# A change to a kernel

A Trainium2 kernel in raw Bass. Each change is traced through the code before it is run; then its result is given, and at the end why.

## The inputs

From the reference program:

~~~python
D_MODEL = 1024
BATCH = 1
SEQ = 512
DEPTH = 1
DEC_BATCH = 8
DEC_SEQ = 4
PAST_LEN = 256
PAGE_SIZE = 128
HEAD_DIM = 64
H_A = 4
DSA_PAIRS = ((128, 1), (512, 4), (2048, 16))
H_B_GROUP = 2
H_B = H_B_GROUP * len(DSA_PAIRS)
H_C = 6
W_A = H_A * HEAD_DIM
W_B = H_B * HEAD_DIM
W_C = H_C * HEAD_DIM
N_BRANCH = 3
MLSTM_CHUNK = 64
FORGET_BIAS = 3.0
MOBA_BLOCK = 256
MOBA_TOPK = 3
MOBA_QCHUNK = 64
REL_BUCKETS = 32
REL_MAX_DIST = 2048
D_FF = ((8 * D_MODEL + 3 * 256 - 1) // (3 * 256)) * 256
SPLIT_SIZES = (W_A, W_A, W_A, W_A, H_A, H_A, W_B, W_B, W_B, W_C, W_C, W_C, N_BRANCH * D_MODEL)
N_IN = sum(SPLIT_SIZES)
SPLIT_IDX = [int(i) for i in np.cumsum(SPLIT_SIZES)[:-1]]
EPS = 1e-6
kernel_name = 'hybrid_mlstm_dilated_moba_decoder_step'
~~~

The reference program's inputs, by name, type and shape:

~~~text
x_prompt: float32 [1, 512, 1024]
x_sample: float32 [8, 4, 1024]
state_mlstm_C: float32 [1, 8, 4, 64, 64]
state_mlstm_n: float32 [1, 8, 4, 64]
state_mlstm_m: float32 [1, 8, 4]
cache_dsa_kv1: float32 [1, 8, 128, 2, 2, 64]
cache_dsa_kv2: float32 [1, 8, 256, 2, 2, 64]
cache_dsa_kv3: float32 [1, 8, 256, 2, 2, 64]
cache_moba_k: float32 [1, 20, 128, 6, 64]
cache_moba_v: float32 [1, 20, 128, 6, 64]
page_table: int32 [8, 2]
norm_mix: float32 [1, 1024]
w_in: float32 [1, 1024, 6408]
b_if: float32 [1, 8]
mlstm_gain: float32 [1, 256]
rel_bias: float32 [32, 12]
w_br_a: float32 [1, 256, 1024]
w_br_b: float32 [1, 384, 1024]
w_br_c: float32 [1, 384, 1024]
w_out: float32 [1, 1024, 1024]
norm_ffn: float32 [1, 1024]
w_gate_up: float32 [1, 1024, 5632]
w_down: float32 [1, 2816, 1024]
norm_final: float32 [1024]
~~~

## The kernel

This version passes the check below. Parts that the changes do not touch are left out, as marked.

~~~python
from contextlib import ExitStack
import numpy as np
import concourse.bass as bass
from concourse import mybir
ALU = mybir.AluOpType
ACT = mybir.ActivationFunctionType
AXX = mybir.AxisListType.X
F32 = mybir.dt.float32
F32R = mybir.dt.float32r
P = 128
D = 1024
KD = D // P
TP, NB, TB = 512, 8, 4
TS = NB * TB
T = TP + TS
# ... lines 16 to 65 left out
C_ID, C_CM, C_SM, C_BM = 0, 128, 256, 288
# ... lines 67 to 92 left out
        self.eng, self.sem, self.n = eng, sem, 0
# ... lines 94 to 112 left out
def build(nc, I, O, X):
    with ExitStack() as ctx:
# ... lines 115 to 117 left out
        ctx.enter_context(nc.sbuf_tensor("whole", [P, (top - low) // 4 - 16], F32))
        sems = {}
        def sem(name):
            if name not in sems:
                sems[name] = ctx.enter_context(nc.semaphore(name))
            return sems[name]
# ... lines 124 to 135 left out
        ident = con[:, C_ID:C_ID + P]
# ... lines 137 to 161 left out
        qT = Map(a_q)("qT", [P, 8, T])
# ... lines 163 to 178 left out
        PTs = m("PTs", [P, 2, TP])
# ... lines 180 to 232 left out
        ring = [Map(a_v)("ring0", [P, 16, P]), Map(a_v + 8192)("ring1", [P, 16, P]),
                Map(a_v + 16384)("ring2", [P, 16, P]), Map(a_s)("ring3", [P, 16, P])]
# ... lines 235 to 250 left out
        acc = ctx.enter_context(nc.psum_tensor("acc", [P, 8, 512], F32))
# ... lines 252 to 254 left out
        def rows(w, k0, k1, c0, n):
            return w[k0 * P:k1 * P, c0:c0 + n].rearrange("(k p) n -> p k n", p=P)
# ... lines 257 to 288 left out
        for j in range(0, KD, 2):
            for k0, k1 in DOWN:
                add_load([(0, 0, rows(w_dn, k0, k1, j * P, 256))], k1 - k0)
# ... lines 292 to 294 left out
        for n, (parts, _) in enumerate(loads):
# ... lines 296 to 300 left out
        holder, before = {}, {}
# ... lines 302 to 311 left out
        for w in range(n_all):
            sum_at[w] = n_sum
            g = []
            if info.get(w, ("",))[0] == "br":
                for k0, k1 in ((0, 2), (2, 5), (5, 8)):
                    for half in range(2):
                        g.append(allot(w) + (True, True, half, k0, k1))
# ... lines 319 to 330 left out
        def raw_block(w):
            load, kts, ncol, off = blocks[w]
            v = raw[:, load % 3, 0:kts * ncol].rearrange("p (k n) -> p k n", n=ncol)
            return v[:, :, off:off + P]
        def split_block(t, w):
            return t[:, w % 2, 0:blocks[w][1] * P].rearrange("p (k n) -> p k n", n=P)
        def load_weights(sp, n):
            parts, ncol = loads[n]
            if n >= 3:
                sp.wait_ge(w_lo_done, last_block[n - 3] + 1)
            for k0, c0, src in parts:
                k, mcol = src.shape[1], src.shape[2]
                dst = raw[:, n % 3, k0 * ncol:(k0 + k) * ncol].rearrange("p (k n) -> p k n", n=ncol)
                sp.dma_start(dst[:, :, c0:c0 + mcol], src).then_inc(w_loaded[n % 3], 16)
# ... lines 345 to 354 left out
        def products(pe, side, w, x_hi, x_lo, kx=0, part=None, late=False):
# ... lines 356 to 359 left out
            for place, ((idx, bank, first, last, half, k0, k1), k) in enumerate(order):
                if k == k0 and first and before[idx] is not None:
# ... lines 362 to 365 left out
                for c, (a, b) in enumerate(((hi, x_hi), (hi, x_lo), (lo, x_hi))):
                    ins = nc.tensor.matmul(acc[:, bank, 0:HALF[half]], a[:, k, :], two(b[:, kx + k, :], half),
                                           start=first and k == k0 and c == 0,
# ... lines 369 to 381 left out
        turns = [w for w, (n, _) in enumerate(kinds) if n[0] in "kv"]
        k_stores = [t for t, w in enumerate(turns) if kinds[w][0] in ("kb", "kc")]
        v_turns = [t for t, w in enumerate(turns) if kinds[w][0][0] == "v"]
# ... lines 385 to 390 left out
        def turned_from(t):
            name, i = kinds[turns[t]]
            return kT[:, Q0[name[1]] + i, :] if name[0] == "k" else v_st[:, v_turns.index(t) % 2, :]
        def token_place(t):
            name, i = kinds[turns[t]]
# ... lines 396 to 405 left out
        def store_tok(pool, t):
            pool.wait_ge(sem("tok_done"), 2 * t + 2)
            prompt, sample = token_place(t)
            name, i = kinds[turns[t]]
            s = 0 if name[0] == "k" else 1
            done = k_stored[k_stores.index(t) % 2] if s == 0 else sem("v_stored")
            if name[1] == "b":
                lw = min((128, 512, 2048)[i], TP)
                dst = o_pkv[i][0, 0].rearrange("(i p) s h d -> p i s (h d)", p=P)[:, :, s, :]
                pool.dma_start(dst, prompt[:, NT - lw // P:NT, :]).then_inc(done, 16)
                n = LW[i]
                dst = o_skv[i][0, :, n - TB:n, s].rearrange("b t h d -> b t (h d)")
                pool.dma_start(dst, sample).then_inc(done, 16)
            else:
                o_p, o_s = ((o_pk, o_sk), (o_pv, o_sv))[s]
                dst = o_p[0, 0].rearrange("(i p) h d -> p i (h d)", p=P)[:, :, P * i:P * (i + 1)]
                pool.dma_start(dst, prompt).then_inc(done, 16)
                dst = o_s[0].rearrange("b t h d -> (b t) (h d)")[:, P * i:P * (i + 1)]
                pool.dma_start(dst, sample).then_inc(done, 16)
        dil = [(i, [2 * g + j for g in range(3)]) for i in range(NT) for j in range(2)]
        units = dil + [(i, [h]) for i in range(NT) for h in range(6, HEADS)]
        ND, NU = len(dil), len(units)
        segs, unit_segs, widths = [], [], []
        for u, (i, heads) in enumerate(units):
            off, mine = 0, []
            for h in heads:
                k0 = max(0, i - 1) if kind_of(h) == 1 else 0
                mine.append(len(segs))
                segs.append((u, i, h, k0, off))
                off += P * (i + 1 - k0)
            unit_segs.append(mine)
# ... lines 437 to 447 stand in the diff
        ring_order = [(what, q) for what in "kv" for q in range(6)]
        ring_in = [sem(f"ring_in{i}") for i in range(4)]
        ring_count = []
        for n, (_, q) in enumerate(ring_order):
            ring_count.append((ring_count[n - 4] if n >= 4 else 0) + (16 if q < 3 else 256))
        def ring_tiles(what, q):
            n = ring_order.index((what, q))
            return ring[n % 4], ring_in[n % 4], ring_count[n]
        def turned_p(half, g, c):
            if half == 0:
                return (2, 5 * HD + HD * g) if c == 2 else (2, HD * (2 * g + c - (g > 0)))
            return (2, HD * g) if c == 2 else (6, HD * (2 * g + c))
        O4_BANK = (7, 5)
        def gated_part(k, c):
            return mt[:, c, :] if c < 2 else sq[:, k % 2, :]
        x_order = (0, 1, NT, 2, 3)
        A_OFF = (0, 512, 896, 1152)
        with nc.Block() as blk:
            @blk.sync
            def _(sp):
                def beside():
                    yield 2.6
                    sp.wait_ge(sem("rstd_done"), 2)
                    for h in range(HA):
                        p = par(h)
                        sp.dma_start(C0n[p:p + HD, :, h // 2, 0:HD], I["state_mlstm_C"][0, :, h].rearrange("b k v -> k b v")).then_inc(sem("st_in"), 16)
                        sp.dma_start(C0n[p:p + HD, :, h // 2, HD], I["state_mlstm_n"][0, :, h].rearrange("b k -> k b"),
                                     allow_slow_non_contiguous=True).then_inc(sem("st_in"), 16)
                    for g in range(3):
                        yield 4 + g
                        n = LW[g]
                        sp.dma_start(o_skv[g][0, :, 0:n - TB].rearrange("b w s h d -> b (w s h d)"),
                                     caches[g][0, :, TB:n].rearrange("b w s h d -> b (w s h d)")).then_inc(sem("moved_up"), 16)
                    yield T_BLK + 1
                    pages = [sp.value_load(I["page_table"][n // 2:n // 2 + 1, n % 2:n % 2 + 1], min_val=0, max_val=19)
                             for n in range(16)]
                    when = (0.4, 0.41, 0.42, 0.43, 1.55, 2.05, 2.55, 3.05, 3.55, 4.05, 4.3, 4.5)
                    for n, time in enumerate(when):
                        yield T_SA + time
                        what, q = ring_order[n]
# ... lines 488 to 493 stand in the diff
                            was, qq = ring_order[n - 4]
                            if was == "k":
                                sp.wait_ge(sem("kt_tr"), NB * (qq + 1))
                            else:
                                sp.wait_ge(sem("o4"), qq + 1)
                        s = "kv".index(what)
                        if q < 3:
                            c = NB * LW[q] // P
                            src = caches[q].rearrange("o b (c p) s h d -> p (o b c) s (h d)", p=P)
                            sp.dma_start(ring[n % 4][:, 0:c, :], src[:, :, s, :]).then_inc(ring_in[n % 4], 16)
                        else:
                            cache = I["cache_moba_k"] if what == "k" else I["cache_moba_v"]
                            for m, page in enumerate(pages):
                                src = cache[0, bass.ds(page, 1)].rearrange("o p h d -> p (o h d)")
                                sp.dma_start(ring[n % 4][:, m, :], src[:, P * (q - 3):P * (q - 2)]).then_inc(ring_in[n % 4], 16)
                side = Side(beside())
                sp.dma_start(con[:, C_ID:C_ID + P], X["con"][:, C_ID:C_ID + P]).then_inc(sem("con_in"), 16)
                sp.dma_start(vrow[0:8, :], I["norm_mix"].rearrange("o (k p) -> (o k) p", p=P)).then_inc(sem("vec_in"), 16)
                for i in (0, 1, NT, 2, 3):
                    if i < NT:
                        sp.dma_start(x_tok[:, i, :], I["x_prompt"][0, P * i:P * (i + 1), :]).then_inc(sem(f"x_in{i}"), 16)
                    else:
                        sp.dma_start(x_tok[0:TS, i, :], I["x_sample"].rearrange("b t d -> (b t) d")).then_inc(sem(f"x_in{i}"), 16)
                    if i == 0:
                        sp.dma_start(vrow[8:16, :], I["norm_ffn"].rearrange("o (k p) -> (o k) p", p=P)).then_inc(sem("vec_in"), 16)
                        sp.dma_start(vrow[16:24, :], I["norm_final"].rearrange("(k p) -> k p", p=P)).then_inc(sem("vec_in"), 16)
                        sp.dma_start(vrow[24:26, :], I["mlstm_gain"].rearrange("o (k p) -> (o k) p", p=P)).then_inc(sem("vec_in"), 16)
                    if i == 1:
                        load_weights(sp, 0)
                sp.dma_start(con[:, P:C_W], X["con"][:, P:C_W]).then_inc(sem("masks_in"), 16)
                load_weights(sp, 1)
                sp.dma_start(bif[:, :], I["b_if"].rearrange("o (c h) -> (o h) c", c=2),
                             allow_slow_non_contiguous=True).then_inc(sem("row_in"), 16)
                sp.dma_start(m0_row[:, :], I["state_mlstm_m"].rearrange("o b h -> (o h) b"),
                             allow_slow_non_contiguous=True).then_inc(sem("row_in"), 16)
                sp.dma_start(scan[:, :, :], X["scan"]).then_inc(sem("row_in"), 16)
                sp.dma_start(rowc[:, :], X["rowc"]).then_inc(sem("row_in"), 16)
                sp.dma_start(oh[:, :, :], X["oh"]).then_inc(sem("oh_in"), 16)
                sp.dma_start(rb[0:32, :], I["rel_bias"]).then_inc(sem("oh_in"), 16)
                sp.dma_start(sel4[:, :, :], X["sel4"]).then_inc(sem("sel4_in"), 16)
                for n in range(2, len(loads)):
                    if n >= 3:
                        side.until(last_block[n - 3])
                    load_weights(sp, n)
                for i in range(NT + 1):
                    sp.wait_ge(sem("y_left"), i + 1)
                    sp.wait_ge(sem("y_right"), i + 1)
                    if i < NT:
                        sp.dma_start(o_yp[0, P * i:P * (i + 1), :], o_st[:, i, :]).then_inc(sem("y_stored"), 16)
                    else:
                        sp.dma_start(o_ys.rearrange("b t d -> (b t) d"), o_st[0:TS, i, :]).then_inc(sem("y_stored"), 16)
                sp.wait_ge(sem("moved_up"), 48)
                sp.wait_ge(sem("y_stored"), 16 * (NT + 1))
            @blk.gpsimd
            def _(pool):
# ... lines 549 to 599 left out
                tb = [t for t in range(len(turns)) if kinds[turns[t]][0][1] != "a"]
# ... lines 601 to 614 left out
                pool.wait_ge(sem("s_used"), ND * 3)
# ... lines 616 to 620 left out
                pool.wait_ge(sem("s_used"), len(segs))
# ... lines 622 to 633 left out
                pool.wait_ge(sem("v_stored"), 32 * 6)
# ... lines 635 to 638 left out
            def _(pe):
# ... lines 640 to 661 left out
                def turn():
                    for t, w in enumerate(turns):
                        yield w + 1 + 5 / 16
                        pe.wait_ge(acc_ev, sum_at[w] + 2)
                        if t >= 1:
                            pe.wait_ge(sem("tok_done"), 2 * t)
                        src = turned_from(t)
                        for i in range(NT):
                            ins = nc.tensor.transpose(acc[:, 2, P * i:P * (i + 1)], src[:, P * i:P * (i + 1)], ident)
                        ins.then_inc(sem("tok_tr"), 1)
                        yield w + 1 + 11 / 16
                        pe.wait_ge(sem("tok_done"), 2 * t + 1)
                        nc.tensor.transpose(acc[0:TS, 2, 0:P], src[:, TP:T], ident).then_inc(sem("tok_tr"), 1)
                def mlstm():
                    yield 3.45
                    pe.wait_ge(sem("rows_done"), 2)
                    for i in range(NT):
                        nc.tensor.transpose(acc[:, 3, HA * i:HA * (i + 1)], rA[:, P * i:P * (i + 1)], ident[0:HA, 0:HA])
                        nc.tensor.transpose(acc[:, 3, 16 + HA * i:16 + HA * (i + 1)], m_row[:, P * i:P * (i + 1)], ident[0:HA, 0:HA])
                    nc.tensor.transpose(acc[0:TS, 3, 32:36], rA[:, TP:T], ident[0:HA, 0:HA])
                    nc.tensor.transpose(acc[0:TS, 3, 36:40], m_row[:, TP:T], ident[0:HA, 0:HA])
                    pe.wait_ge(sem("tails_done"), 1)
                    nc.tensor.transpose(acc[0:TS, 3, 40:44], tails[:, 0:TS], ident[0:HA, 0:HA])
                    nc.tensor.transpose(acc[0:TS, 3, 44:48], tails[:, TS:2 * TS], ident[0:HA, 0:HA]).then_inc(sem("bytok_tr"), 1)
# ... lines 686 to 690 left out
                    for h in range(HA):
                        p = par(h)
                        for i in range(NT):
# ... lines 694 to 700 left out
                            nc.tensor.matmul(acc[:, 3 + u % 3, 0:TP - P * i], kT[p:p + HD, h // 2, P * i:P * (i + 1)],
                                             qT[p:p + HD, h // 2, P * i:TP], start=True, stop=True).then_inc(sem("a_s"), 1)
# ... lines 703 to 724 left out
                    for h in (0, 2, 1, 3):
                        p = par(h)
                        ins = nc.tensor.matmul(acc[0:TS, 4, TS * h:TS * (h + 1)], kT[p:p + HD, h // 2, TP:T],
                                               qT[p:p + HD, h // 2, TP:T], start=True, stop=True)
# ... lines 729 to 752 left out
                    for h in range(HA):
                        p = par(h)
                        yield T_MS + 1.95 + 0.5 * h
                        pe.wait_ge(sem("vb_done"), h + 1)
                        if h >= 1:
                            pe.wait_ge(sem("cn_done"), h)
                        for half in range(2):
                            ins = nc.tensor.matmul(acc[p:p + HD, 4 + half, 0:4 * (HD + 1)], kws[:, HD * h:HD * (h + 1)],
                                                   Vb[:, 4 * half:4 * half + 4, :], start=True, stop=True)
                        ins.then_inc(sem("sst_mm"), 1)
                    yield T_MS + 4.85
                    pe.wait_ge(sem("hn_done"), 1)
                    for pr in range(2):
                        for i in range(NT + 1):
                            n = P if i < NT else TS
                            b, c = (3 + 2 * pr, P * i) if i < NT else (4 + 2 * pr, 0)
                            ins = nc.tensor.transpose(acc[:, b, c:c + n], hA[0:n, i, 2 * pr:2 * pr + 2, :].rearrange("p h d -> p (h d)"),
                                                      ident[0:n, 0:n])
                        ins.then_inc(sem("ya_tr"), 1)
                def scores(n):
                    u, i, h, k0, off = segs[n]
                    if n >= 3:
                        pe.wait_ge(sem("s_used"), n - 2)
                    else:
                        pe.wait_ge(sem("ya_done"), 4)
                    p, t = par(h), 2 + h // 2
                    nc.tensor.matmul(acc[:, 3 + n % 3, 0:P * (i + 1 - k0)], qT[p:p + HD, t, P * i:P * (i + 1)],
                                     kT[p:p + HD, t, P * k0:P * (i + 1)], start=True, stop=True).then_inc(sem("s_mm"), 1)
# ... lines 781 to 797 stand in the diff
                                               PTs[:, n % 2, P * k:P * (k + 1)], start=k == 0, stop=k == i - k0)
                    ins.then_inc(sem("o_mm"), 1)
                def attention():
                    for u in range(ND + 1):
                        for c in range(3):
                            if u < ND:
                                yield unit_time(u, (1 + c) / 16)
                                scores(unit_segs[u][c])
                        for c in range(3):
                            if u >= 1:
                                yield T_DIL + u + (5, 8, 12)[c] / 16
# ... lines 809 to 830 stand in the diff
                        g, lo = q % 3, HD * (q // 3)
                        kind = 1 + q if q < 3 else 0
                        w = P * NC4[q]
                        new = acc[lo:lo + HD, 2, TS * g:TS * (g + 1)]
                        rbq = RBs[:, 2 * q:2 * q + 2, :].rearrange("p h n -> p (h n)")
                        nc.tensor.matmul(acc[lo:lo + HD, 3 + g, 0:w], rbq, sel4[:, kind, 2 * P - w:2 * P], start=True, stop=False)
                        nc.tensor.matmul(new.rearrange("p (b t) -> p b t", t=TB), rbq,
                                         sel4[:, kind, 2 * P:2 * P + TB].unsqueeze(1).broadcast_to([P, NB, TB]),
                                         start=True, stop=False)
                        nc.tensor.matmul(new, Qs[:, q, :], kTn[:, q, :], start=False, stop=True).then_inc(sem("new_mm"), 1)
                    def turn_k(n):
                        q, b = divmod(n, NB)
                        if n >= 2:
                            pe.wait_ge(sem("kt_ev"), n - 1)
                        tiles, done, count = ring_tiles("k", q)
                        pe.wait_ge(done, count)
                        for c in range(NC4[q]):
                            ins = nc.tensor.transpose(acc[:, 6 + n % 2, P * c:P * (c + 1)], tiles[:, NC4[q] * b + c, :], ident)
                        ins.then_inc(sem("kt_tr"), 1)
                    yield T_SA + 1
                    pe.wait_ge(sem("o_ev"), len(segs))
                    turn_k(0)
                    for n in range(6 * NB):
                        q, b = divmod(n, NB)
                        yield T_SA + 1 + n / 16
                        if n + 1 < 6 * NB:
                            turn_k(n + 1)
                        pe.wait_ge(sem("kt_ev"), n + 1)
# ... lines 859 to 869 left out
                def sample_outputs():
                    for half in range(2):
                        yield T_SA + (3.65, 4.62)[half]
# ... lines 873 to 887 left out
                        for g in range(3):
                            q = 3 * half + g
                            out = acc[0:HD, O4_BANK[half], P * g:P * (g + 1)]
                            for b in range(NB):
                                yield T_SA + 4.0 + (q + b / NB) / 4
# ... lines 893 to 903 left out
                def sample_turns():
                    for half in range(2):
                        yield T_SA + (5.1, 5.62)[half]
                        pe.wait_ge(sem("osb_ev"), half + 1)
                        for g in range(3):
                            ins = nc.tensor.transpose(acc[:, 3 + half, HD * g:HD * (g + 1)], Osb[:, half, g, :], ident[0:HD, 0:HD])
                        ins.then_inc(sem("ot_tr"), 1)
                def x_turned(n):
# ... lines 912 to 916 left out
                    for k in range(KD):
                        ins = nc.tensor.transpose(acc[:, 2 + 2 * (n % 2) + k // 4, P * (k % 4):P * (k % 4) + rows],
                                                  x_tok[0:rows, i, P * k:P * (k + 1)], ident[0:rows, 0:rows])
# ... lines 920 to 923 left out
                nc.tensor.transpose(acc[:, 7, 0:26], vrow[:, :], ident[0:26, 0:26]).then_inc(sem("v_tr"), 1)
# ... lines 925 to 960 left out
                for i in range(NT + 1):
# ... lines 962 to 965 left out
                    for k in range(KD):
                        ins = nc.tensor.transpose(acc[0:n, 2 * (i % 3) + k // 4, P * (k % 4):P * (k % 4 + 1)],
                                                  xT[:, k, P * i:P * i + n], ident)
                    ins.then_inc(sem("y_tr"), 1)
            @blk.scalar
            def _(act):
                a = Steps(act, sem("act_step"))
                def rstd_rows():
# ... lines 974 to 981 left out
                    nc.scalar.copy(rstd[:, 0:TP], acc[:, 6, :]).then_inc(sem("rstd_done"), 1)
                    nc.scalar.copy(rstd[:, TP:T], acc[:, 7, 64:64 + TS]).then_inc(sem("rstd_done"), 1)
                def bias_rows():
                    for n, kind in enumerate((1, 2, 3, 0)):
# ... lines 986 to 988 left out
                        nc.scalar.copy(tab[0:m, n, 0:512], acc[0:m, b, 0:512]).then_inc(sem("tab_ev"), 1)
                        nc.scalar.copy(tab[0:m, n, 512:REV], acc[0:m, b + 1, 0:REV - 512]).then_inc(sem("tab_ev"), 1)
                def turn():
                    yield 4
                    act.wait_ge(sem("va_one"), 1)
                    for t, w in enumerate(turns):
# ... lines 995 to 1003 left out
                        src, ssrc = acc[:, 2, 0:TP], acc[0:TS, 2, 0:P]
                        if name == "va":
                            src = src.rearrange("p (i h d) -> p i h d", h=2, d=HD)
                            ssrc = ssrc.rearrange("p (h d) -> p h d", d=HD)
                        else:
                            src = src.rearrange("p (i c) -> p i c", c=P)
                        nc.scalar.copy(pr, src).then_inc(sem("tok_done"), 1)
                        yield w + 1 + 13 / 16
                        act.wait_ge(sem("tok_tr"), 2 * t + 2)
                        nc.scalar.copy(sa, ssrc).then_inc(sem("tok_done"), 1)
                def mlstm():
# ... lines 1015 to 1023 left out
                    a.then(nc.scalar.copy(by_tok[:, 0:32], acc[:, 3, 0:32]))
                    a.then(nc.scalar.copy(by_tok[0:TS, 32:48], acc[0:TS, 3, 32:48]))
                    a.then(nc.scalar.activation(e_m[:, 0:16], by_tok[:, 16:32], ACT.Exp, scale=-1.0))
                    nc.scalar.activation(e_m[0:TS, 16:20], by_tok[0:TS, 36:40], ACT.Exp, scale=-1.0).then_inc(sem("bytok_done"), 1)
                    for h in range(HA):
                        yield 4.1 + 0.2 * h
                        act.wait_ge(sem("g_mm"), h + 1)
                        nc.scalar.copy(G[:, h, :], acc[:, 4 + h, :]).then_inc(sem("g_ev"), 1)
# ... lines 1032 to 1037 left out
                        act.wait_ge(sem("w_arg"), u + 1)
                        bias = by_tok[:, HA * i + h:HA * i + h + 1]
                        Wb = W[:, u % 2]
                        if i < NT - 1:
                            nc.scalar.activation(Wb[:, P:TP - P * i], G[:, h, P * (i + 1):TP], ACT.Exp, bias=bias)
                        nc.scalar.activation(Wb[:, 0:P], Wb[:, 0:P], ACT.Exp, bias=bias).then_inc(sem("w_done"), 1)
                    yield T_MS + 0.4
                    act.wait_ge(sem("sw_arg"), 1)
                    for h in range(HA):
                        ins = nc.scalar.activation(W[0:TS, 1, TS * h:TS * (h + 1)], W[0:TS, 1, TS * h:TS * (h + 1)], ACT.Exp,
                                                   bias=by_tok[0:TS, 32 + h:33 + h])
                    ins.then_inc(sem("sw_done"), 1)
                    yield T_MS + 2.1
                    act.wait_ge(acc_ev, sum_at[9])
                    nc.scalar.activation(oaT[:, :, :], oaT[:, :, :], ACT.Sigmoid).then_inc(sem("oa_done"), 1)
                    yield T_MS + 4.1
                    act.wait_ge(sem("rs_arg"), 1)
                    nc.scalar.activation(rs[:, :], rs[:, :], ACT.Sqrt, bias=eps[:, :], scale=1.0 / HD).then_inc(sem("rs_std"), 1)
                def exps(u):
                    act.wait_ge(sem("m_done"), u + 1)
                    if u >= 4:
                        act.wait_ge(sem("p_done"), u - 3)
                    s = scores_in(u)
                    nc.scalar.activation(s, s, ACT.Exp, bias=mx[:, u % 4:u % 4 + 1],
                                         accum_out=dn[:, u % 4:u % 4 + 1]).then_inc(sem("e_done"), 1)
                def turned(n):
                    u, i, h, k0, off = segs[n]
                    act.wait_ge(sem("pt_tr"), n + 1)
# ... lines 1066 to 1072 stand in the diff
                            if u >= 1:
                                yield T_DIL + u + (6, 9, 13)[c] / 16
                                turned(unit_segs[u - 1][c])
                                if c == 0 and u < ND:
                                    exps(u)
# ... lines 1078 to 1091 stand in the diff
                            _, j, r = info[w]
                            yield w + 1.3
                            act.wait_ge(acc_ev, sum_at[w] + 2)
                            nc.scalar.activation(gs[j % 2][:, r, :], gs[j % 2][:, r, :], ACT.Tanh, scale=0.5).then_inc(sem("g_tanh"), 1)
                def sample():
                    for n in range(6 * NB):
                        yield T_SA + 1 + (n - 0.5) / 16
                        act.wait_ge(sem("kt_tr"), n + 1)
                        if n >= 2:
                            act.wait_ge(sem("qk4"), n - 1)
                        w = P * NC4[n // NB]
                        nc.scalar.copy(KTs[:, n % 2, 0:w], acc[:, 6 + n % 2, 0:w]).then_inc(sem("kt_ev"), 1)
                def sample_softmax():
                    for half in range(2):
                        lo = HD * half
                        for g in range(3):
                            yield T_SA + (3.12, 4.2)[half] + 0.065 * g
                            act.wait_ge(sem("mx4"), half + 1)
                            s = S4[lo:lo + HD, g, :]
                            nc.scalar.activation(s, s, ACT.Exp, bias=mx4[lo:lo + HD, g:g + 1],
                                                 accum_out=dn4[lo:lo + HD, g:g + 1]).then_inc(sem("e4"), 1)
                        yield T_SA + (3.75, 4.65)[half]
                        act.wait_ge(sem("pt4"), half + 1)
                        if half == 1:
                            act.wait_ge(sem("o4"), 3)
                        bk, at = turned_p(half, 0, 2)
                        nc.scalar.copy(PTn[:, :, :], acc[0:TS, bk, at:at + 3 * HD].rearrange("p (g n) -> p g n", n=HD)
                                       ).then_inc(sem("ptn_ev"), 1)
                        act.wait_ge(sem("pad_zero"), 1)
                        for g in range(3):
                            q = 3 * half + g
                            yield T_SA + (3.76, 3.77, 4.27, 4.66, 4.8, 5.05)[q]
# ... lines 1124 to 1128 left out
                            nc.scalar.copy(bass.AP(to.tensor, to.offset, [to.ap[0], [TS, n], [2 * HD + TB, NB], [1, TB]]),
                                           acc[:, bk, at:at + n * TS].rearrange("p (x b t) -> p x b t", x=n, t=TB)
                                           ).then_inc(sem("pad_ev"), 1)
                def merge():
# ... lines 1133 to 1135 left out
                    for k in range(8):
# ... lines 1137 to 1139 left out
                        nc.scalar.copy(y_hi[:, k, :], qT[:, k, :]).then_inc(sem("y_hi_done"), 1)
# ... lines 1141 to 1153 left out
                def feed():
# ... lines 1155 to 1159 left out
                    for w in range(n_wout, n_gu):
# ... lines 1161 to 1167 left out
                        else:
                            k = 2 * j + r - 2
                            act.wait_ge(sem("s_done"), k + 1)
                            nc.scalar.copy(s_hi[:, k, :], gx[:, r - 2, :]).then_inc(sem("s_hi_done"), 1)
# ... lines 1172 to 1181 left out
                nc.scalar.copy(vecs[:, :], acc[:, 7, 0:26]).then_inc(sem("vecs_done"), 1)
                def x_copied(m):
# ... lines 1184 to 1187 left out
                    nc.scalar.copy(xT[:, :, P * i:P * i + n].rearrange("p (b k) n -> p b k n", b=2),
# ... lines 1189 to 1211 left out
            def _(dve):
                v = Steps(dve, sem("dve_step"))
                def evac(w, half):
                    if w < n_proj:
                        name, i = kinds[w]
                        idx, src, ready = summed(w, half)
                        dve.wait_ge(mm_done, ready)
                        r = two(rstd, half)
                        if name == "if":
                            v.do(nc.vector.tensor_tensor(two(i_row, half), src[0:HA], r[0:HA], ALU.mult))
                            v.then(nc.vector.tensor_tensor(two(f_row, half), src[32:32 + HA], r[32:32 + HA], ALU.mult))
                            nc.vector.nop().then_inc(acc_ev, 1)
                            return
                        if name[0] == "v":
                            n = v_turns.index(turns.index(w))
# ... lines 1227 to 1231 left out
                        else:
                            dst = (qT if name[0] == "q" else kT)[:, Q0[name[1]] + i, :]
# ... lines 1234 to 1237 left out
                        if name in ("ka", "qb", "qc"):
                            nc.vector.scalar_tensor_tensor(two(dst, half), src, SCALE, r, ALU.mult, ALU.mult).then_inc(acc_ev, 1)
                        else:
                            nc.vector.tensor_tensor(two(dst, half), src, r, ALU.mult).then_inc(acc_ev, 1)
                    elif w < n_merge and info[w][0] == "gate":
                        _, j, r = info[w]
                        idx, src, ready = summed(w, half)
# ... lines 1245 to 1249 left out
                        if w == n_proj and half == 0:
                            dve.wait_ge(sem("tok_tr"), 2 * len(turns) - 2)
                        dve.wait_ge(mm_done, ready)
                        nc.vector.tensor_tensor(two(gs[j % 2][:, r, :], half), src, two(rstd, half), ALU.mult).then_inc(acc_ev, 1)
                    elif w < n_merge:
                        k = info[w][1]
                        g, n = gs[(k // 2) % 2], k % 2
                        for c in ((0,) if half == 0 else (1, 2)):
# ... lines 1258 to 1262 left out
                            for hf in range(2):
                                idx, src, ready = summed(w, 2 * c + hf)
                                dve.wait_ge(mm_done, ready)
                                nc.vector.scalar_tensor_tensor(two(gated_part(k, c), hf), two(g[:, 2 * c + n, :], hf), 1.0, src,
# ... lines 1267 to 1269 left out
                    elif w < n_wout:
                        k = w - n_merge
                        idx, src, ready = summed(w, half)
                        dve.wait_ge(mm_done, ready)
                        nc.vector.tensor_tensor(two(xT[:, k, :], half), src, two(xT[:, k, :], half), ALU.add).then_inc(acc_ev, 1)
# ... lines 1275 to 1279 left out
                    elif w < n_gu:
# ... lines 1281 to 1289 left out
                        idx, src, ready = summed(w, half)
                        dve.wait_ge(mm_done, ready)
                        dst = gx[:, r, :] if r < 2 else sg[:, r - 2, :]
                        nc.vector.tensor_tensor(two(dst, half), src, two(rstd, half), ALU.mult).then_inc(acc_ev, 1)
# ... lines 1294 to 1297 left out
                    else:
# ... lines 1299 to 1302 left out
                        idx, src, ready = summed(w, half)
                        dve.wait_ge(mm_done, ready)
                        nc.vector.tensor_tensor(two(xT[:, k, :], half), src, two(xT[:, k, :], half), ALU.add).then_inc(acc_ev, 1)
# ... lines 1306 to 1320 left out
                def merge():
                    for k in range(8):
                        yield n_proj + (11.75 if k < 4 else 12.02)
                        dve.wait_ge(sem("y_hi_done"), k + 1)
                        nc.vector.tensor_tensor(y_lo[:, k, :], qT[:, k, :], y_hi[:, k, :].bitcast(F32), ALU.subtract).then_inc(sem("y_lo_done"), 1)
# ... lines 1326 to 1332 left out
                def rstd_rows():
# ... lines 1334 to 1336 left out
                    for i in range(NT + 1):
                        nc.vector.tensor_scalar(diag[:, i, :], ident, ssx[:, i:i + 1], None, ALU.mult).then_inc(sem("diag_done"), 1)
                    dve.wait_ge(sem("rstd_done"), 2)
                def mlstm():
# ... lines 1341 to 1422 left out
                    for h in range(HA):
                        p = par(h)
                        at = QpA[p:p + HD, h // 2, 0, 0:1]
                        v.do(nc.vector.tensor_copy(
                            bass.AP(at.tensor, at.offset, [at.ap[0], [TS + TB, NB], [1, TB]]),
                            qT[p:p + HD, h // 2, TP:T].rearrange("p (b t) -> p b t", t=TB)))
# ... lines 1429 to 1494 left out
                    for pr in range(2):
                        dve.wait_ge(sem("ya_tr"), pr + 1)
                        for b, c0, c1 in ((3 + 2 * pr, 0, TP), (4 + 2 * pr, TP, T)):
                            nc.vector.scalar_tensor_tensor(qT[:, pr, c0:c1], acc[:, b, 0:c1 - c0], vecs[:, 24 + pr:25 + pr],
                                                           oaT[:, pr, c0:c1], ALU.mult, ALU.mult).then_inc(sem("ya_done"), 1)
                def biased(u):
                    for n in unit_segs[u]:
                        _, i, h, k0, off = segs[n]
                        w = P * (i + 1 - k0)
                        if n == 0:
                            dve.wait_ge(sem("ttb_in"), 16)
                            dve.wait_ge(sem("a_out"), 160)
                            for b in range(2):
                                dve.wait_ge(sem(f"st_stored{b}"), 16 * HA)
                        if u == ND:
                            dve.wait_ge(sem("ttc_in"), 16)
                        dve.wait_ge(sem("s_mm"), n + 1)
                        if n == unit_segs[u][0]:
                            if u >= ND:
                                dve.wait_ge(sem("pt_tr"), unit_segs[max(u - 5, ND - 1)][-1] + 1)
                            elif u >= 2:
                                dve.wait_ge(sem("pt_tr"), unit_segs[u - 2][-1] + 1)
                        c0 = P * (NT - 1 - i + k0)
                        nc.vector.tensor_tensor(scores_in(u)[:, off:off + w], acc[:, 3 + n % 3, 0:w],
                                                bias_of(h, c0, w), ALU.add).then_inc(sem("s_used"), 1)
                    dve.wait_ge(sem("s_used"), unit_segs[u][-1] + 1)
                    if u >= 4:
                        dve.wait_ge(sem("e_done"), u - 3)
                    nc.vector.tensor_reduce(mx[:, u % 4:u % 4 + 1], scores_in(u), AXX, ALU.max,
                                            negate=True).then_inc(sem("m_done"), 1)
                def normal(u):
                    dve.wait_ge(sem("e_done"), u + 1)
                    v.then(nc.vector.reciprocal(dn[:, u % 4:u % 4 + 1], dn[:, u % 4:u % 4 + 1]))
                    nc.vector.tensor_scalar(scores_in(u), scores_in(u), dn[:, u % 4:u % 4 + 1], None,
                                            ALU.mult).then_inc(sem("p_done"), 1)
                def collect(n):
                    _, i, h, k0, off = segs[n]
# ... lines 1532 to 1537 stand in the diff
                            yield unit_time(u, 4 / 16)
                            biased(u)
                        if u >= 1:
                            yield T_DIL + u + 8 / 16
                            collect(unit_segs[u - 1][0])
                            yield T_DIL + u + 12 / 16
                            collect(unit_segs[u - 1][1])
                        if u < ND:
                            yield unit_time(u, 14 / 16)
                            normal(u)
# ... lines 1548 to 1564 stand in the diff
                    nc.vector.tensor_copy(kTn[:, :, :], kT[:, 2:8, TP:T]).then_inc(sem("new4"), 1)
                    nc.vector.tensor_copy(vn[:, :], v_tok[0:TS, NT, :]).then_inc(sem("new4"), 1)
                    dve.wait_ge(sem("zero4"), 1)
                    dve.wait_ge(sem("rb4_in"), 64)
                    for h in range(2):
                        p = HD * h
                        v.do(nc.vector.tensor_copy(Qs[p:p + HD, :, TS * h:TS * (h + 1)], qT[p:p + HD, 2:8, TP:T]))
                    for t in range(TB):
                        r = slice(32 * t, 32 * (t + 1))
                        v.do(nc.vector.tensor_copy(RBs[r, :, :].rearrange("p h (b t) -> p h b t", t=TB)[:, :, :, t],
                                                   rb4[r, :].unsqueeze(2).broadcast_to([32, HEADS, NB])))
                    v.sync()
                    nc.vector.nop().then_inc(sem("q4"), 1)
                    yield T_SA + 1.1
                    dve.wait_ge(sem("new_mm"), 6)
                    dve.wait_ge(sem("mask_in"), 16)
                    new = S4[:, :, 256:288]
                    v.then(nc.vector.tensor_tensor(new, acc[:, 2, 0:96].rearrange("p (g n) -> p g n", n=TS), new, ALU.add))
                    nc.vector.nop().then_inc(sem("new_read"), 1)
                def queries():
                    for q in range(6):
                        yield T_SA + 0.25 + q / 2
                        if q == 0:
                            dve.wait_ge(sem("qpad_zero"), 1)
                        if q >= 2:
                            dve.wait_ge(sem("qk4"), NB * (q - 1))
                        for h in range(2):
                            p = HD * h
                            at = Qpad[p:p + HD, q % 2, 0, TS * h:TS * h + 1]
                            v.do(nc.vector.tensor_copy(
                                bass.AP(at.tensor, at.offset, [at.ap[0], [2 * TS + TB, NB], [1, TB]]),
                                qT[p:p + HD, 2 + q, TP:T].rearrange("p (b t) -> p b t", t=TB)))
                        v.sync()
                        nc.vector.nop().then_inc(sem("qpad_done"), 1)
                def sample_softmax():
                    for half in range(2):
                        yield T_SA + (2.6, 4.02)[half]
# ... lines 1602 to 1615 left out
                        yield T_SA + (3.3, 4.4)[half]
# ... lines 1617 to 1623 left out
                def sample_collect():
                    for half in range(2):
                        yield T_SA + (4.8, 5.55)[half]
# ... lines 1627 to 1629 left out
                        yield T_SA + (5.2, 5.65)[half]
                        dve.wait_ge(sem("ot_tr"), half + 1)
                        for h in range(2):
                            p = HD * h
                            nc.vector.tensor_copy(qT[p:p + HD, 2 + 3 * half:5 + 3 * half, TP:T],
# ... lines 1635 to 1692 left out
    arrays.update(con=wide_constants(), rowc=row_constants(), scan=scan_constants(), oh=bias_selectors(),
                  sel4=sample_selectors(), mask4=sample_masks())
# ... lines 1695 to 1703 left out
~~~

## The check

Each version is built for the chip and then run in the instruction-level simulator with its race detector on. The run must end, and the outputs must be finite and agree with the reference within bounds. A version can fail by a data race, a semaphore race, a deadlock, NaN or inf, wrong values, a read of memory that it has not written, or a refusal by the build. The simulator fills memory that was never written with NaN and refuses most reads of bytes that still belong to an earlier tile.

## Change 1, to the kernel above

~~~diff
--- before.py
+++ after.py
@@ -437,11 +437,13 @@
             widths.append(off)
         T_DIL, T_BLK = 18, 27
         T_ML, T_MS = 8, 12
-        T_SA = 33
+        T_SA = 33.25
         def unit_time(u, part):
             return T_DIL + u + part if u < ND else T_BLK + (u - ND + part) / 4
         def scores_in(u):
             return Sb[:, u % 2, 0:widths[u]] if u < ND else Sc[:, (u - ND) % 5, 0:widths[u]]
+        def turned_bank(u):
+            return 2 if u > ND and (u - ND) % 2 else 6
         def bias_of(h, c0, w):
             return (TTb[:, h] if h < 6 else TTc[:, h - 6])[:, c0:c0 + w]
         NC4 = (1, 2, 2, 2, 2, 2)
@@ -488,6 +490,7 @@
                         if n < 4:
                             sp.wait_ge(sem("o_mm"), len(segs))
                             sp.wait_ge(sem("new4"), 2)
+                            sp.wait_ge(sem("v_stored"), 32 * 6)
                             if n == 0:
                                 sp.dma_start(S4[:, :, :], X["mask4"]).then_inc(sem("mask_in"), 16)
                         else:
@@ -781,17 +784,22 @@
                 def turn_p(n):
                     u, i, h, k0, off = segs[n]
                     pe.wait_ge(sem("p_done"), u + 1)
-                    if n >= 1:
-                        pe.wait_ge(sem("pt_ev"), n)
+                    if u < ND + 2:
+                        if n >= 1:
+                            pe.wait_ge(sem("pt_ev"), n - max(u - ND, 0))
+                    else:
+                        pe.wait_ge(sem("pt_ev"), n - 1)
+                    if u == ND + 1:
+                        pe.wait_ge(sem("tok_done"), 2 * len(turns))
                     src = scores_in(u)
                     for k in range(i + 1 - k0):
-                        ins = nc.tensor.transpose(acc[:, 6, P * k:P * (k + 1)], src[:, off + P * k:off + P * (k + 1)], ident)
+                        ins = nc.tensor.transpose(acc[:, turned_bank(u), P * k:P * (k + 1)], src[:, off + P * k:off + P * (k + 1)], ident)
                     ins.then_inc(sem("pt_tr"), 1)
                 def outputs(n):
                     u, i, h, k0, off = segs[n]
                     pe.wait_ge(sem("pt_ev"), n + 1)
                     if n >= 1:
-                        pe.wait_ge(sem("o_ev"), n)
+                        pe.wait_ge(sem("o_ev"), n - max(u - ND, 0) % 2)
                     p = par(h)
                     for k in range(i + 1 - k0):
                         ins = nc.tensor.matmul(acc[p:p + HD, 7, 0:P], v_tok[:, k0 + k, HD * h:HD * (h + 1)],
@@ -809,22 +817,25 @@
                                 turn_p(unit_segs[u - 1][c])
                                 yield T_DIL + u + (7, 11, 15)[c] / 16
                                 outputs(unit_segs[u - 1][c])
-                    for c in range(NU - ND + 3):
-                        u = ND + c
+                    for u in range(ND, NU + 4, 2):
                         if u < NU:
                             yield unit_time(u, 0)
                             scores(unit_segs[u][0])
-                        if 3 <= c:
-                            yield unit_time(u, 0.25)
+                            scores(unit_segs[u + 1][0])
+                        if u >= ND + 4:
+                            yield unit_time(u, 0.5)
+                            outputs(unit_segs[u - 4][0])
                             outputs(unit_segs[u - 3][0])
-                        if 2 <= c < NU - ND + 2:
-                            yield unit_time(u, 0.75)
+                        if ND + 2 <= u < NU + 2:
+                            yield unit_time(u, 1.3)
                             turn_p(unit_segs[u - 2][0])
+                            turn_p(unit_segs[u - 1][0])
                 def sample():
                     yield T_SA + 0.7
                     pe.wait_ge(sem("q4"), 1)
                     pe.wait_ge(sem("sel4_in"), 16)
                     pe.wait_ge(sem("s_used"), len(segs))
+                    pe.wait_ge(sem("pt_ev"), len(segs))
                     pe.wait_ge(sem("tok_done"), 2 * len(turns))
                     for q in range(6):
                         yield T_SA + 0.7 + q / 24
@@ -1066,7 +1077,7 @@
                     if n >= 2:
                         act.wait_ge(sem("o_mm"), n - 1)
                     w = P * (i + 1 - k0)
-                    nc.scalar.copy(PTs[:, n % 2, 0:w], acc[:, 6, 0:w]).then_inc(sem("pt_ev"), 1)
+                    nc.scalar.copy(PTs[:, n % 2, 0:w], acc[:, turned_bank(u), 0:w]).then_inc(sem("pt_ev"), 1)
                 def attention():
                     for u in range(ND + 1):
                         for c in range(3):
@@ -1078,14 +1089,19 @@
                             elif c == 0:
                                 yield unit_time(u, 7 / 16)
                                 exps(u)
-                    for c in range(NU - ND + 3):
-                        u = ND + c
-                        if 3 <= c:
-                            yield unit_time(u, 0.1)
-                            turned(unit_segs[u - 3][0])
-                        if c < NU - ND:
+                    for u in range(ND, NU + 2, 2):
+                        if u < NU:
                             yield unit_time(u, 0.6)
                             exps(u)
+                        if u >= ND + 2:
+                            yield unit_time(u, 1.45)
+                            turned(unit_segs[u - 2][0])
+                        if u < NU:
+                            yield unit_time(u, 1.6)
+                            exps(u + 1)
+                        if u >= ND + 2:
+                            yield unit_time(u, 1.75)
+                            turned(unit_segs[u - 1][0])
                 def gates():
                     for w in range(n_proj, n_merge):
                         if info[w][0] == "gate":
@@ -1532,6 +1548,10 @@
                     p = par(h)
                     dve.wait_ge(sem("o_mm"), n + 1)
                     nc.vector.tensor_copy(qT[p:p + HD, 2 + h // 2, P * i:P * (i + 1)], acc[p:p + HD, 7, 0:P]).then_inc(sem("o_ev"), 1)
+                def collect_two(n):
+                    _, i, h, k0, off = segs[n]
+                    dve.wait_ge(sem("o_mm"), n + 2)
+                    nc.vector.tensor_copy(qT[:, 2 + h // 2, P * i:P * (i + 1)], acc[:, 7, 0:P]).then_inc(sem("o_ev"), 2)
                 def attention():
                     for u in range(ND + 1):
                         if u < ND:
@@ -1548,17 +1568,16 @@
                         if u >= 1:
                             yield T_DIL + u + 1
                             collect(unit_segs[u - 1][2])
-                    for c in range(NU - ND + 3):
-                        u = ND + c
-                        if c < NU - ND:
+                    for u in range(ND, NU + 4):
+                        if u < NU:
                             yield unit_time(u, 0.3)
                             biased(u)
-                        if 3 <= c:
-                            yield unit_time(u, 0.5)
-                            collect(unit_segs[u - 3][0])
-                        if 1 <= c < NU - ND + 1:
+                        if ND + 1 <= u < NU + 1:
                             yield unit_time(u, 0.6)
                             normal(u - 1)
+                        if u >= ND + 4 and (u - ND) % 2 == 0:
+                            yield unit_time(u, 0.9)
+                            collect_two(unit_segs[u - 4][0])
                 def sample():
                     yield T_SA + 0.1
                     dve.wait_ge(sem("tok_done"), 2 * len(turns))
~~~

### Trace

1. Inventory, in diff order.
   - `T_SA` 33 → 33.25. New `turned_bank(u)` gives PSUM bank 2 for `u > ND` with odd `u - ND` and bank 6 otherwise.
   - SP: the first four ring loads also wait `v_stored` ≥ 192.
   - PE: `turn_p` has new `pt_ev` waits, one `tok_done` wait and a new destination bank. `outputs` has a new `o_ev` wait. The block loop goes in pairs. `sample` waits `pt_ev` ≥ len(segs).
   - ACT: `turned` reads `turned_bank(u)`. The loop goes in pairs.
   - DVE: `collect_two` covers 128 partitions of bank 7 and adds 2 to `o_ev`. The loop runs over single units and collects on every second one.

2. Numbers. `dil` has 4·2 = 8 units of three segments, so ND = 8. The block part adds 4·6 = 24 units, so NU = 32 and len(segs) = 48. For u ≥ 8 the segment is n = u + 16, and d = u − 8.

3. `turn_p`: can a transpose overwrite a bank that ACT has not copied?
   - u < 8: max(u − ND, 0) = 0, so the wait is `pt_ev` ≥ n, as before.
   - d=0, n=24: `pt_ev` ≥ 24, bank 6, whose previous user is segment 23. Covered.
   - d=1, n=25: `pt_ev` ≥ 24, bank 2.
   - d=2, n=26: ≥ 25, so segment 24 has left bank 6.
   - d=3, n=27: ≥ 26, so segment 25 has left bank 2.
   - d=23, n=47: ≥ 46, so segment 45 has left bank 2.
   - ACT alone increments `pt_ev`, on its copies, and the skill's PSUM page calls its queue strict FIFO. Every reuse of a bank is therefore ordered.

4. Bank 2 at its first new use. Does `turn()` still own it? Its last transposes come before `tok_done` = 2·len(turns), and `u == ND + 1` waits for exactly that. Is that wait circular? The last possible turn (w=26) has its second transpose at 27.6875 on PE and its copy at 27.8125 on ACT. `turn_p(9)` comes at 27 + 3.3/4 = 27.825, after that transpose on PE. On ACT, `turned` of unit 8 is at 27.8625, after the copy. `exps(10)` at 27.65 lies in front of the copy and needs `scores` of unit 10, issued at 27.5. No circle. The gate accumulator banks come from left-out `allot` lines; the printed code puts no gate block in bank 2, where `sample` also works while gates run.

5. Bank 2 at the end. `new` starts there with `start=True`. Segment 47 was turned into bank 2, and `pe.wait_ge(sem("pt_ev"), len(segs))` stands before it. ACT issues the last `turned` at 27 + 25.75/4 = 33.44, against 33.95 on PE. Closed.

6. `outputs` and `collect_two` on bank 7.
   - n=24 waits `o_ev` ≥ 24, n=25 waits ≥ 24, n=26 waits ≥ 26, n=46 waits ≥ 46, n=47 waits ≥ 46.
   - `collect_two(24)` waits `o_mm` ≥ 26 and makes `o_ev` 26. The twelfth, on 46, makes 48, which `turn_k(0)` expects.
   - The odd matmul runs while the even result is unread. Do its `start` bits harm it? The heads are (6,7), (8,9), (10,11), so the pair uses partitions 0–63 and 64–127. The Trainium skill's PSUM page confines the clearing to the quadrants written and says that it clears bits, not data. DVE reads only after both matmuls, so no bank collision arises.
   - Both heads have the same h//2 and i, so the full-height copy goes to the correct `qT` slab. `scores` of both read that slab earlier, and DVE has waited `s_mm` for them in `biased`.

7. `PTs` has two slots. `turned(n)` waits `o_mm` ≥ n − 1, the matmul of n − 2. In PE iteration u, `outputs` of u−4 and u−3 precede `turn_p` of u−2 and u−1. The matmuls that ACT needs are ahead in PE's queue. n=26 needs `o_mm` 25, which is `outputs` of unit 8, issued at u=12 before `turn_p(10)` at u=12. But `turned` of unit 10 is also in ACT's iteration 12. Consistent.

8. Deadlock search on a middle round, u=16.
   - PE: `scores(16)`, `scores(17)` (the latter needs `s_used` through unit 14), `outputs(12)`, `outputs(13)`, `turn_p(14)`, `turn_p(15)`.
   - ACT: `exps(16)`, `turned` of 14, `exps(17)`, `turned` of 15.
   - DVE: `biased(16)`, `normal(15)`, collect 12/13, `biased(17)`, `normal(16)`.
   - `outputs(13)` needs `turned` of 13, the last item of ACT's round 14. That needs `turn_p(13)` of PE's round 14, which needs `normal(13)`, DVE's round 14.
   - `normal(15)` needs `exps(15)`, ACT's round 14, behind `turned` of 12, whose transpose precedes `scores(16)`.
   - `turn_p(15)` needs `normal(15)`, issued before the collect. The collect needs only outputs already ahead.
   - Each edge points backwards. First round: no turn and no output. Last: `turn_p(30)`, `(31)` at u=32 and `outputs(30)`, `(31)` at u=34, with the final collect at 33.725. Coverage is complete.

9. Five `Sc` slots: `biased(u)` waits for the turn of u−5, issued on PE in round u−4 or u−3, ahead of the scores it needs. `mx` and `dn`, modulo 4, keep their `e_done` and `p_done` waits. Score banks 3 to 5 keep `s_used` ≥ n − 2.

10. DVE's `sample` step at 33.35 precedes the last collect at 33.725. Could `zero4` wait for something behind it? The pool lines are left out. Before the change the step was at 33.1, with collects through d=20 and `normal` of the last unit still ahead at 33.15. After it, collects reach d=21 and that `normal` is in front. PE may also issue both outputs of the next pair. Less is held back than before.

11. SP: `v_stored` gets 6 turns · 32 = 192, the full total, so no intermediate DMA count is trusted. The pool waits for the same total without any printed ring dependence. Ring times 33.65, 34.8, 35.3, 35.8, 36.3, 36.8, 37.3, 37.55, 37.75 fall in the same whole blocks as before, so they sit between the same weight loads.

12. The shift against `merge`. The last collect for samples moves from 38.65 to 38.9, and DVE's `merge` for k < 4 stays at 38.75. Is it now ahead of something it needs? k=0..3 uses `qT` 0..3; half 0 fills 2..4 at 38.45, still earlier. Half 1 fills 5..7 at 38.9, before k ≥ 4 at 39.02. A circle would need ACT's copy for k < 4 to wait for half 1; that wait is in left-out lines, and the printed split at k=4 fits the halves.

13. Weighing. Bank reuse, both slot rings and the pairwise queues close with numbers. The riskiest new access is the transpose into bank 2, closed by `tok_done` at `ND + 1`, `pt_ev` ≥ n − 1 and `pt_ev` ≥ 48 before `new`. What remains is the hidden wait of step 12, a possible deadlock without printed evidence. The forecast is a pass.

Verdict before the run: it passes the check (chance of passing: 83 in 100).

### Result

The version passed the check. It also gave the right result on a Trainium2 chip.

## Why change 1 passed

A near version failed with a data race:

~~~text
RaceCondition: Single-core race (core 0)
WRITE(ring0_128) without proper synchronization with prior op READ(v_tok_73) that updates v_stored to 112, but this WRITE only waited on v_stored >= 96. Both are SDMA packets (numbered per (queue, engine) ring, over the whole run, in the order their producers registered them): prior is packets on SWDGE queue 0 (qPoolDynamic) engines 0,1,2,3,4,5,6,7,8,9,10,11,12,13,14,15 (#43 on engine 0); current is packets on HWDGE queue of SP (qSPDynamicHW) engines 0,1,2,3,4,5,6,7,8,9,10,11,12,13,14,15 (#51 on engine 0): different DMA queues, and nothing but a waited semaphore orders packets across queues. R [cut]
[cut]
~~~

From that version to this one:

~~~diff
--- before.py
+++ after.py
@@ -491,4 +491,5 @@
                             sp.wait_ge(sem("o_mm"), len(segs))
                             sp.wait_ge(sem("new4"), 2)
+                            sp.wait_ge(sem("v_stored"), 32 * 6)
                             if n == 0:
                                 sp.dma_start(S4[:, :, :], X["mask4"]).then_inc(sem("mask_in"), 16)
~~~

The easiest place to break is the reuse of the `v_tok` bytes by the ring. SP's load into `ring[0]` or `ring[1]` must come after every DMA in `store_tok` that still reads the `v_tok` bytes under it. The waits on `o_mm` and `new4` cover the PE and DVE readers, but not the pool queue's stores. The line `sp.wait_ge(sem("v_stored"), 32 * 6)` covers those. Only "b" and "c" values reach `v_stored`, six turns with two DMAs of 16 each, so 192 is the full total.

The near version differs by that line alone. Its message names WRITE(`ring0_128`) against READ(`v_tok_73`), which brings `v_stored` to 112, while the write was ordered only behind 96. Since 96 is three turns, 112 is the first DMA of the fourth turn, likely its `prompt` store. The deciding rule is in the message: nothing but a waited semaphore orders packets across queues. The skill's DMA page also asks for a completion wait.

The kernel before the change lacks this wait and passes. The printed lines do not show which chain ordered the two there; an indirect one altered by the new schedule is likely.

The other new risk, transposes into bank 2, is held by `tok_done` at `ND + 1`, `pt_ev` ≥ n − 1, and `pt_ev` ≥ `len(segs)` before `new`.

The trace in hindsight. The forecast was right. Steps 3 to 8 decided it, and their recount holds: `pt_ev` 24, 24, 25, 26 for segments 24 to 27, `o_ev` ending at 48, the last collect at 33.725.

Step 11 confirmed 192 as the full total but never asked which bytes the wait guards: pool stores reading `v_tok` under `ring0`. Step 13 ranked bank 2 as riskiest; the near run shows the ring load was a demonstrated one.

Steps 4 (`allot`), 10 (`zero4`) and 12 (ACT's copy in `merge`) rested partly on left-out lines. The pass settles the deadlock doubts of steps 10 and 12 for this build.

To carry over. When a schedule change shifts loads into a buffer laid over older data, list every reader of that data, stores on another DMA queue included, and find for each that does not share the load's queue a completion wait to its full count, or an indirect chain of waits or explicit drains that proves it complete, that precedes the load.
